# Weight low-part split moved from the GpSimd engine to the Vector engine across all phases

A Trainium2 kernel in raw Bass, reviewed for correctness before it was run.

## The reference

~~~python
import jax, jax.numpy as jnp
from jax import lax
import numpy as np
D_MODEL = 1024
BATCH = 1
SEQ = 512
DEPTH = 1
HEAD_DIM = 64
N_HEADS_A = 8
N_KV_A = 2
N_HEADS_B = 8
N_KV_B = 2
WIDTH_A = N_HEADS_A * HEAD_DIM
WIDTH_B = N_HEADS_B * HEAD_DIM
MIX_WIDTH = WIDTH_A + WIDTH_B
Q_BLOCK = 128
WINDOW = 128
GRID_W = 64
ROPE_THETA = 10000.0
EPS = 1e-6
D_FF = ((8 * D_MODEL + 3 * 256 - 1) // (3 * 256)) * 256
IN_COLS = (N_HEADS_A + 2 * N_KV_A + N_HEADS_B + 2 * N_KV_B) * HEAD_DIM
SPLITS = tuple(int(s) for s in np.cumsum([WIDTH_A, N_KV_A * HEAD_DIM, N_KV_A * HEAD_DIM,
                                           WIDTH_B, N_KV_B * HEAD_DIM])[:])
def rms_norm(x, g):
    xf = x.astype(jnp.float32)
    y = xf * lax.rsqrt(jnp.mean(xf * xf, axis=-1, keepdims=True) + EPS)
    return (y * g.astype(jnp.float32)).astype(x.dtype)
def apply_rope(x, ang):
    cos = jnp.cos(ang)[None, :, None, :].astype(x.dtype)
    sin = jnp.sin(ang)[None, :, None, :].astype(x.dtype)
    x1, x2 = jnp.split(x, 2, axis=-1)
    return jnp.concatenate([x1 * cos - x2 * sin, x2 * cos + x1 * sin], axis=-1)
def global_attention(q, k, v):
    B, S, Hq, D = q.shape
    Hkv = k.shape[2]
    G = Hq // Hkv
    nb = S // Q_BLOCK
    qb = q.reshape(B, nb, Q_BLOCK, Hkv, G, D).transpose(1, 0, 2, 3, 4, 5)
    scale = D ** -0.5
    def one_block(qi):
        s = jnp.einsum('bqkgd,bskd->bkgqs', qi, k).astype(jnp.float32) * scale
        p = jax.nn.softmax(s, axis=-1).astype(v.dtype)
        return jnp.einsum('bkgqs,bskd->bqkgd', p, v)
    o = lax.map(one_block, qb)
    return o.transpose(1, 0, 2, 3, 4, 5).reshape(B, S, Hq * D)
def window_attention(q, k, v, sink):
    B, S, Hq, D = q.shape
    Hkv = k.shape[2]
    G = Hq // Hkv
    nb = S // Q_BLOCK
    C = 3 * Q_BLOCK
    qb = q.reshape(B, nb, Q_BLOCK, Hkv, G, D)
    pad = ((0, 0), (Q_BLOCK, Q_BLOCK), (0, 0), (0, 0))
    kp = jnp.pad(k, pad).reshape(B, nb + 2, Q_BLOCK, Hkv, D)
    vp = jnp.pad(v, pad).reshape(B, nb + 2, Q_BLOCK, Hkv, D)
    kb = jnp.concatenate([kp[:, :-2], kp[:, 1:-1], kp[:, 2:]], axis=2)
    vb = jnp.concatenate([vp[:, :-2], vp[:, 1:-1], vp[:, 2:]], axis=2)
    scale = D ** -0.5
    s = jnp.einsum('bnqkgd,bnckd->bnkgqc', qb, kb).astype(jnp.float32) * scale
    blk = jnp.arange(nb)[:, None, None]
    qpos = blk * Q_BLOCK + jnp.arange(Q_BLOCK)[None, :, None]
    kpos = (blk - 1) * Q_BLOCK + jnp.arange(C)[None, None, :]
    valid = (jnp.abs(kpos - qpos) <= WINDOW) & (kpos >= 0) & (kpos < S)
    s = jnp.where(valid[None, :, None, None], s, -jnp.inf)
    sink_l = sink.astype(jnp.float32).reshape(1, 1, Hkv, G, 1, 1)
    m = jnp.maximum(jnp.max(s, axis=-1, keepdims=True), sink_l)
    e = jnp.exp(s - m)
    den = jnp.sum(e, axis=-1, keepdims=True) + jnp.exp(sink_l - m)
    p = (e / den).astype(v.dtype)
    o = jnp.einsum('bnkgqc,bnckd->bnqkgd', p, vb)
    return o.reshape(B, S, Hq * D)
def first_inputs(seed: int = 0) -> dict:
    key = jax.random.key(seed)
    ks = jax.random.split(key, 16)
    f32 = jnp.float32
    def gain(k, n):
        return 1.0 + 0.05 * jax.random.normal(k, (DEPTH, n), f32)
    def dense(k, fan_in, fan_out):
        return jax.random.normal(k, (DEPTH, fan_in, fan_out), f32) * fan_in ** -0.5
    return {
        "x": jax.random.normal(ks[0], (BATCH, SEQ, D_MODEL), f32),
        "norm_mix_pre": gain(ks[1], D_MODEL),
        "w_in": dense(ks[2], D_MODEL, IN_COLS),
        "q_norm_a": gain(ks[3], HEAD_DIM),
        "k_norm_a": gain(ks[4], HEAD_DIM),
        "sink_b": 0.5 * jax.random.normal(ks[5], (DEPTH, N_HEADS_B), f32),
        "group_norm_a": gain(ks[6], WIDTH_A),
        "group_norm_b": gain(ks[7], WIDTH_B),
        "w_out": dense(ks[8], MIX_WIDTH, D_MODEL),
        "norm_mix_post": gain(ks[9], D_MODEL),
        "norm_ffn_pre": gain(ks[10], D_MODEL),
        "w_gate": dense(ks[11], D_MODEL, D_FF),
        "w_up": dense(ks[12], D_MODEL, D_FF),
        "w_down": dense(ks[13], D_FF, D_MODEL),
        "norm_ffn_post": gain(ks[14], D_MODEL),
    }
def first_block(x, norm_mix_pre, w_in, q_norm_a, k_norm_a, sink_b, group_norm_a, group_norm_b,
              w_out, norm_mix_post, norm_ffn_pre, w_gate, w_up, w_down, norm_ffn_post):
    B, S, _ = x.shape
    rows = S // GRID_W
    t = jnp.arange(S, dtype=jnp.float32)
    row = jnp.broadcast_to(jnp.arange(rows, dtype=jnp.float32)[:, None], (rows, GRID_W)).reshape(S)
    col = jnp.broadcast_to(jnp.arange(GRID_W, dtype=jnp.float32)[None, :], (rows, GRID_W)).reshape(S)
    ax_pairs = HEAD_DIM // 4
    freq_ax = ROPE_THETA ** (-jnp.arange(ax_pairs, dtype=jnp.float32) / ax_pairs)
    ang_axial = jnp.concatenate([row[:, None] * freq_ax[None, :], col[:, None] * freq_ax[None, :]], axis=-1)
    n_pairs = HEAD_DIM // 2
    freq_1d = ROPE_THETA ** (-jnp.arange(n_pairs, dtype=jnp.float32) / n_pairs)
    ang_1d = t[:, None] * freq_1d[None, :]
    for l in range(DEPTH):
        h = rms_norm(x, norm_mix_pre[l])
        proj = h @ w_in[l]
        qa, ka, va, qb, kb, vb = jnp.split(proj, SPLITS, axis=-1)
        qa = apply_rope(rms_norm(qa.reshape(B, S, N_HEADS_A, HEAD_DIM), q_norm_a[l]), ang_axial)
        ka = apply_rope(rms_norm(ka.reshape(B, S, N_KV_A, HEAD_DIM), k_norm_a[l]), ang_axial)
        va = va.reshape(B, S, N_KV_A, HEAD_DIM)
        out_a = global_attention(qa, ka, va)
        qb = apply_rope(qb.reshape(B, S, N_HEADS_B, HEAD_DIM), ang_1d)
        kb = apply_rope(kb.reshape(B, S, N_KV_B, HEAD_DIM), ang_1d)
        vb = vb.reshape(B, S, N_KV_B, HEAD_DIM)
        out_b = window_attention(qb, kb, vb, sink_b[l])
        mixed = jnp.concatenate([rms_norm(out_a, group_norm_a[l]),
                                 rms_norm(out_b, group_norm_b[l])], axis=-1) @ w_out[l]
        x = x + rms_norm(mixed, norm_mix_post[l])
        h = rms_norm(x, norm_ffn_pre[l])
        f = (jax.nn.silu(h @ w_gate[l]) * (h @ w_up[l])) @ w_down[l]
        x = x + rms_norm(f, norm_ffn_post[l])
    return x
CHUNK = 64
MIX_WIDTH_2 = D_MODEL
ATTN_WIDTH = MIX_WIDTH_2 // 2
N_HEADS = 8
HEAD_DIM_2 = ATTN_WIDTH // N_HEADS
POOL_WIDTH = MIX_WIDTH_2 - ATTN_WIDTH
POOL_WINDOWS = (2, 4, 8, 16)
N_POOL_GROUPS = len(POOL_WINDOWS)
POOL_GROUP = POOL_WIDTH // N_POOL_GROUPS
IN_WIDTH = 3 * ATTN_WIDTH + N_HEADS + POOL_WIDTH
D_FF_2 = -(-(8 * D_MODEL) // (3 * 256)) * 256
def rmsnorm(x, g):
    xf = x.astype(jnp.float32)
    y = xf * lax.rsqrt(jnp.mean(xf * xf, axis=-1, keepdims=True) + EPS)
    return (y * g.astype(jnp.float32)).astype(x.dtype)
def forgetting_attention(q, k, v, log_f):
    S, Dh = q.shape[2], q.shape[3]
    c = jnp.cumsum(log_f, axis=-1)
    qf = q.astype(jnp.float32) * (Dh ** -0.5)
    kf = k.astype(jnp.float32)
    vf = v.astype(jnp.float32)
    outs = []
    for i in range(S // Q_BLOCK):
        q0, q1 = i * Q_BLOCK, (i + 1) * Q_BLOCK
        logits = jnp.einsum('bhqd,bhkd->bhqk', qf[:, :, q0:q1], kf[:, :, :q1])
        logits = logits + c[:, :, q0:q1, None] - c[:, :, None, :q1]
        t_pos = jnp.arange(q0, q1)[:, None]
        s_pos = jnp.arange(q1)[None, :]
        logits = jnp.where(s_pos <= t_pos, logits, -jnp.inf)
        p = jax.nn.softmax(logits, axis=-1)
        outs.append(jnp.einsum('bhqk,bhkd->bhqd', p, vf[:, :, :q1]))
    return jnp.concatenate(outs, axis=2).astype(q.dtype)
def multiscale_pool(u, w_pool, pool_scale):
    B, S, C = u.shape
    uf = u.astype(jnp.float32)
    cs = jnp.concatenate([jnp.zeros((B, 1, C), jnp.float32), jnp.cumsum(uf, axis=1)], axis=1)
    t = jnp.arange(S)
    groups = []
    for g, w in enumerate(POOL_WINDOWS):
        lo, hi = g * POOL_GROUP, (g + 1) * POOL_GROUP
        start = jnp.maximum(t + 1 - w, 0)
        csg = cs[:, :, lo:hi]
        window_sum = csg[:, 1:] - csg[:, start]
        count = (t + 1 - start).astype(jnp.float32)[None, :, None]
        groups.append(window_sum / count - uf[:, :, lo:hi])
    pooled = jnp.stack(groups, axis=2)
    mixed = jnp.einsum('bsgc,gcd->bsgd', pooled, w_pool.astype(jnp.float32)).reshape(B, S, C)
    return (mixed * pool_scale.astype(jnp.float32)).astype(u.dtype)
def second_inputs(seed: int = 0) -> dict:
    key = jax.random.key(seed)
    ks = jax.random.split(key, 13)
    f32 = jnp.float32
    nrm = lambda k, shape, scale: jax.random.normal(k, shape, f32) * scale
    return {
        "x": jax.random.normal(ks[0], (BATCH, SEQ, D_MODEL), f32),
        "norm1_g": 1.0 + nrm(ks[1], (DEPTH, D_MODEL), 0.05),
        "w_in": nrm(ks[2], (DEPTH, D_MODEL, IN_WIDTH), D_MODEL ** -0.5),
        "b_forget": 2.0 + nrm(ks[3], (DEPTH, N_HEADS), 0.5),
        "w_pool": nrm(ks[4], (DEPTH, N_POOL_GROUPS, POOL_GROUP, POOL_GROUP), POOL_GROUP ** -0.5),
        "pool_scale": 1.0 + nrm(ks[5], (DEPTH, POOL_WIDTH), 0.1),
        "w_out": nrm(ks[6], (DEPTH, MIX_WIDTH_2, D_MODEL), MIX_WIDTH_2 ** -0.5),
        "norm2_g": 1.0 + nrm(ks[7], (DEPTH, D_MODEL), 0.05),
        "w_gate": nrm(ks[8], (DEPTH, D_MODEL, D_FF_2), D_MODEL ** -0.5),
        "w_up": nrm(ks[9], (DEPTH, D_MODEL, D_FF_2), D_MODEL ** -0.5),
        "w_down": nrm(ks[10], (DEPTH, D_FF_2, D_MODEL), D_FF_2 ** -0.5),
        "final_g": 1.0 + nrm(ks[11], (D_MODEL,), 0.05),
    }
def second_block(x, norm1_g, w_in, b_forget, w_pool, pool_scale, w_out, norm2_g, w_gate, w_up, w_down, final_g):
    B, S, _ = x.shape
    for layer in range(DEPTH):
        h = rmsnorm(x, norm1_g[layer])
        proj = jnp.einsum('bsd,de->bse', h, w_in[layer])
        a0 = ATTN_WIDTH
        q = proj[..., 0:a0]
        k = proj[..., a0:2 * a0]
        v = proj[..., 2 * a0:3 * a0]
        f_logit = proj[..., 3 * a0:3 * a0 + N_HEADS]
        u = proj[..., 3 * a0 + N_HEADS:]
        to_heads = lambda t: t.reshape(B, S, N_HEADS, HEAD_DIM_2).transpose(0, 2, 1, 3)
        log_f = jax.nn.log_sigmoid(f_logit.astype(jnp.float32) + b_forget[layer].astype(jnp.float32))
        log_f = log_f.transpose(0, 2, 1)
        attn = forgetting_attention(to_heads(q), to_heads(k), to_heads(v), log_f)
        attn = attn.transpose(0, 2, 1, 3).reshape(B, S, ATTN_WIDTH)
        pool = multiscale_pool(u, w_pool[layer], pool_scale[layer])
        mixed = jnp.concatenate([attn, pool], axis=-1)
        x = x + jnp.einsum('bse,ed->bsd', mixed, w_out[layer])
        h2 = rmsnorm(x, norm2_g[layer])
        gate = jnp.einsum('bsd,df->bsf', h2, w_gate[layer])
        up = jnp.einsum('bsd,df->bsf', h2, w_up[layer])
        x = x + jnp.einsum('bsf,fd->bsd', jax.nn.silu(gate) * up, w_down[layer])
    return rmsnorm(x, final_g)
def setup_inputs(seed=0):
    out = dict(first_inputs(seed))
    for name, value in second_inputs(seed + 1).items():
        if name != "x":
            out[name + "_2"] = value
    return out
def reference(
    x, norm_mix_pre, w_in, q_norm_a, k_norm_a, sink_b, group_norm_a, group_norm_b, w_out,
    norm_mix_post, norm_ffn_pre, w_gate, w_up, w_down, norm_ffn_post, norm1_g_2, w_in_2,
    b_forget_2, w_pool_2, pool_scale_2, w_out_2, norm2_g_2, w_gate_2, w_up_2, w_down_2,
    final_g_2,
):
    x = first_block(
        x, norm_mix_pre, w_in, q_norm_a, k_norm_a, sink_b, group_norm_a, group_norm_b, w_out,
        norm_mix_post, norm_ffn_pre, w_gate, w_up, w_down, norm_ffn_post,
    )
    return second_block(
        x, norm1_g_2, w_in_2, b_forget_2, w_pool_2, pool_scale_2, w_out_2, norm2_g_2, w_gate_2,
        w_up_2, w_down_2, final_g_2,
    )
_drawn_inputs = setup_inputs
def setup_inputs(seed=0):
    import zlib
    import numpy as np
    out = dict(_drawn_inputs(seed))
    spreads = {}
    factors = {'sink_b': 8.0}
    for name, (base, spread) in spreads.items():
        noise = np.random.default_rng([zlib.crc32(name.encode()), seed]).standard_normal(out[name].shape)
        drawn = base * np.exp(spread * noise) if base else spread * noise
        out[name] = __import__('jax').numpy.asarray(drawn.astype(out[name].dtype))
    for name, factor in factors.items():
        out[name] = (out[name] * factor).astype(out[name].dtype)
    return out
~~~

## The kernel before

This version passed the check below.

Parts that the change does not touch are left out, as marked.

~~~python
from contextlib import ExitStack
import numpy as np
import concourse.bass as bass
from concourse import mybir
F32 = mybir.dt.float32
F32R = mybir.dt.float32r
BF16 = mybir.dt.bfloat16
ACT = mybir.ActivationFunctionType
ALU = mybir.AluOpType
P = 128
S = 512
D = 1024
KT = D // P
HD = 64
HALF = HD // 2
QB = S // P
FF = 2816
FT = FF // P
EPS = 1e-6
SCALE = HD ** -0.5
ROPE_THETA = 10000.0
WINDOWS = (2, 4, 8, 16)
MASKED = -1e30
RING = 4
CH = 8
IN1_VECTOR = 6
SPLIT = 5
PR = 4
PT = 3
TURN = 7
VALUES = 9
VECTOR_LAST, GPSIMD_LAST = (0, 1, 2, 3, 4), (5, 6, 7)
DOWN = (8, 8, 6)
# ... lines 34 to 37 left out
PHASES = [("in1", len(IN1), 1), ("out1", KT, 1), ("gu1", 2 * FT, 1), ("down1", KT, len(DOWN)),
# ... lines 39 to 45 left out
CHUNKS = _c
COLS = {}
# ... lines 48 to 53 left out
NCOLS = _o
NMATS = 5
# ... lines 56 to 64 left out
def build(nc, x_in, w_in, wpool_in, cols_in, mats_in, rope_in, out):
    ctx = ExitStack()
    with ctx:
        def sem(name):
            return ctx.enter_context(nc.semaphore(name))
        base = (nc.sbuf_base + 31) // 32 * 32
        KB = 1024
# ... lines 72 to 141 left out
        banks = [ctx.enter_context(nc.psum_tensor(f"bank{i}", [P, S], F32)) for i in range(8)]
# ... lines 143 to 181 left out
        x_final_g = sem("x_final_gpsimd")
        def over_chunks(eng, lo, hi, step):
            a, b = -(-lo // RING) * RING, hi // RING * RING
            if b - a < 2 * RING:
                a = b = hi
            for c in range(lo, a):
                step(0, c, c % RING)
            if b > a:
                with eng.Fori(0, (b - a) // RING) as i:
                    for j in range(RING):
                        step(i, a + j, j)
            for c in range(b, hi):
                step(0, c, c % RING)
        def act_split(act, c, i=0, per=RING):
            if c >= CHUNKS:
                return
            j = c % RING
            act.wait_ge(loaded[j], (16 * per // RING) * i + 16 * (c // RING + 1))
            if c >= RING:
                act.wait_ge(used, per * i + (c + 1 - RING))
            act.activation(wh[:, j, :, :], raw[:, j, :, :], ACT.Copy).then_inc(high_split, 1)
        def slot_wait(eng, c):
            eng.wait_ge(low_split, c + 1)
        class InPhase:
            def __init__(self, name, tiles, norm, h, kh, kl, vh, vl):
                self.name, self.tiles, self.norm, self.h = name, tiles, norm, h
                self.kh, self.kl, self.vh, self.vl = kh, kl, vh, vl
                self.c0, self.t0 = CHUNK0[name], TILE0[name]
                self.swapped = sem(name + "_swapped")
                self.sq_ready = sem(name + "_head_squares")
                self.aux = sem(name + "_aux")
                self.rh_ready = sem(name + "_head_ln")
                self.rh_exped = sem(name + "_head_rms")
                self.worked = sem(name + "_worked")
                self.fin = Split(name + "_split")
                self.mix = Split(name + "_pool_split")
                self.log = sem(name + "_log")
                self.rotated = sem(name + "_rotated")
                self.scaled = sem(name + "_scaled")
                n = len(tiles)
                self.roped = [m for m in range(n) if "rope" in tiles[m][0]]
                self.normed = [m for m in range(n) if tiles[m][0] == "norm_rope"]
                self.exp_slot = self.normed[-1] + 2 if self.normed else None
                self.lag = {m: 1 if tiles[m][0] == "plain" else
                            self.exp_slot + 1 + self.normed.index(m) - m if tiles[m][0] == "norm_rope" else 2
                            for m in range(n)}
                self.fins = [m for s in range(n + 3) for m in range(n) if m + self.lag[m] == s]
# ... lines 229 to 245 left out
            def aux_index(self, what):
                return self.aux_order.index(what)
            def aux_bank(self, what):
                return banks[4 + self.aux_index(what) % 2]
# ... lines 250 to 293 left out
        EARLY = [(k, j) for k in range(SPLIT) for j in range(4)] + [(k, 0) for k in range(SPLIT, KT)]
        START = [(k, j) for a, b in ((0, 4), (4, 6), (6, 8)) for j in range(2) for k in range(a, b)]
# ... lines 296 to 305 left out
        def pe_in(pe, ph):
            n = len(ph.tiles)
            for m in range(n + 4):
# ... lines 309 to 319 left out
                for what in ph.aux_at[m]:
                    kind, tile = what
                    a = ph.aux_index(what)
                    if a >= 2:
# ... lines 324 to 326 left out
                        elif k2 == "norm_rope":
                            pe.wait_ge(ph.rh_ready, ph.normed.index(t2) + 1)
                        elif k2 == "v":
                            pe.wait_ge(ph.fin.low, ph.fin_count(t2))
# ... lines 331 to 337 left out
                    elif kind == "norm_rope":
                        pe.wait_ge(ph.sq_ready, ph.normed.index(tile) + 1)
                        pe.matmul(bank[:, :], headmean[:, :], squares[ph.normed.index(tile) % 2][:, :], start=True, stop=True).then_inc(ph.aux, 1)
                    elif kind == "v":
                        pe.wait_ge(bank_read, ph.t0 + tile + 1)
# ... lines 343 to 353 left out
        def aux_count(ph, what):
            return len([w for w in ph.aux_order[:ph.aux_index(what) + 1] if w[0] != "sumsq"])
        def vec_in(v, ph):
            n = len(ph.tiles)
            finished = 0
            for m in range(n + 5):
                if finished:
                    v.wait_ge(ph.fin.low, finished)
                if m < n:
                    kind = ph.tiles[m][0]
                    if m >= 2 and ph.tiles[m - 2][0] == "pool":
                        v.wait_ge(ph.worked, ph.worked_order_count(m - 2))
                    rows = slice(0, 8) if kind == "forget" else slice(0, P)
                    v.wait_ge(used, ph.c0 + m + 1)
                    if m == 0:
                        v.wait_ge(ph.norm.ready, 1)
                    if m >= 2 and ph.tiles[m - 2][0] == "v":
                        v.wait_ge(ph.aux, aux_count(ph, ("v", m - 2)))
                    if m >= 2 and ph.tiles[m - 2][0] == "norm_rope":
                        v.wait_ge(ph.sq_ready, ph.normed.index(m - 2) + 1)
                    v.tensor_tensor(ta[rows, m % 2, :], banks[(ph.t0 + m) % 4][rows, :], rstd[rows, :], ALU.mult)\
                        .then_inc(bank_read, 1)
                    if ph is in1 and m < IN1_VECTOR:
                        c = ph.c0 + m + RING
                        v.wait_ge(high_split, c)
                        v.wait_ge(loaded[c % RING], 16 * (c // RING + 1))
                        v.tensor_copy(wh[:, c % RING, :, :], raw[:, c % RING, :, :]).then_inc(high_split, 1)
                if 0 <= m - 1 < n:
                    vec_work(v, ph, m - 1)
                for f in range(n):
                    if f + ph.lag[f] == m:
                        vec_finish(v, ph, f)
                        finished += 1
                if 0 <= m - 4 < n and ph.tiles[m - 4][0] == "pool":
                    g = ph.tiles[m - 4][2]
                    v.wait_ge(ph.mix.high, g + 1)
                    v.scalar_tensor_tensor(ml[:, 4 + g, :], ph.aux_bank(("pool", m - 4))[:, :], col("pool_scale", g),
                                           mh[:, 4 + g, :].bitcast(F32), ALU.mult, ALU.subtract).then_inc(ph.mix.low, 1)
        def vec_work(v, ph, m):
            kind, what, i = ph.tiles[m]
            r = m % 2
            if kind in ("rope", "norm_rope"):
                v.wait_ge(bank_read, ph.t0 + m + 1)
                if ph.roped.index(m) == 0:
                    v.wait_ge(rope_loaded, 16)
                table = 0 if kind == "norm_rope" else 2
                if kind == "norm_rope":
                    ins = v.scalar_tensor_tensor(tb[:, r, :], ta[:, r, :], col("k_norm" if what == "k" else "q_norm"),
                                                 rope[:, table, :], ALU.mult, ALU.mult)
                else:
                    ins = v.tensor_tensor(tb[:, r, :], ta[:, r, :], rope[:, table, :], ALU.mult)
                v.wait_ge(ph.swapped, 4 * (ph.roped.index(m) + 1))
                link(v, "v", ins)
                link(v, "v", v.tensor_tensor(sw[:, r, :], sw[:, r, :], rope[:, table + 1, :], ALU.mult))
                if kind == "rope":
                    v.tensor_tensor(tb[:, r, :], tb[:, r, :], sw[:, r, :], ALU.add).then_inc(ph.worked, 1)
                else:
                    idx = ph.normed.index(m)
                    v.tensor_tensor(nrope[:, idx, :], tb[:, r, :], sw[:, r, :], ALU.add).then_inc(ph.rotated, 1)
                    v.wait_ge(ph.rotated, idx + 1)
            elif kind == "pool":
                if ph.pools.index(m):
                    v.wait_ge(ph.worked, ph.worked_order_count(ph.pools[ph.pools.index(m) - 1]))
                v.wait_ge(bank_read, ph.t0 + m + 1)
                w = WINDOWS[i]
                src, step = ta[:, r, :], 1
                dst = [tb, sw]
                turn = 0
                while step < w:
                    o = dst[turn][:, r, :]
                    v.tensor_copy(o[:, 0:step], src[:, 0:step]).then_inc(v_link, 1)
                    links["v"] += 1
                    link(v, "v", v.tensor_tensor(o[:, step:S], src[:, step:S], src[:, 0:S - step], ALU.add))
                    src, step, turn = o, 2 * step, 1 - turn
                v.tensor_tensor(acc[:, 0:w], src[:, 0:w], cols[:, COLS["inv_count"]:COLS["inv_count"] + w], ALU.mult)\
                    .then_inc(v_link, 1)
                links["v"] += 1
                link(v, "v", v.scalar_tensor_tensor(tb[:, r, w:S], src[:, w:S], 1.0 / w, ta[:, r, w:S], ALU.mult, ALU.subtract))
                v.tensor_tensor(tb[:, r, 0:w], acc[:, 0:w], ta[:, r, 0:w], ALU.subtract).then_inc(ph.worked, 1)
            elif kind == "forget":
                v.wait_ge(bank_read, ph.t0 + m + 1)
                z, l, c = ta[0:8, r, :], sw[0:8, r, :], tb[0:8, r, :]
                link(v, "v", v.tensor_scalar(z, z, col("b_forget", 0, slice(0, 8)), None, ALU.add))
                v.scalar_tensor_tensor(l, z, -1.0, z, ALU.mult, ALU.max).then_inc(ph.log, 1)
                v.wait_ge(ph.log, 3)
                link(v, "v", v.tensor_scalar(z, z, 0.0, None, ALU.min))
                link(v, "v", v.tensor_tensor_scan(c, z, l, 0.0, ALU.add, ALU.subtract))
                v.tensor_scalar(c, c, -1.0 / SCALE, None, ALU.mult).then_inc(ph.worked, 1)
        def vec_finish(v, ph, m):
            kind, what, i = ph.tiles[m]
# ... lines 444 to 471 left out
            else:
                src = tb[:, r, :]
            v.tensor_tensor(low, src, high.bitcast(F32), ALU.subtract).then_inc(ph.fin.low, 1)
        def act_in(act, ph):
            n = len(ph.tiles)
            for m in range(n + 5):
                if m == 0:
                    act_rstd(act, ph.norm, ph.aux_bank(("sumsq", -1)), rstd, D)
                if m < n:
# ... lines 481 to 489 left out
                    if kind == "norm_rope":
                        idx = ph.normed.index(m)
                        if idx >= 2:
                            act.wait_ge(ph.aux, aux_count(ph, ("norm_rope", ph.normed[idx - 2])))
                        act.activation(squares[idx % 2][:, :], ta[:, r, :], ACT.Square).then_inc(ph.sq_ready, 1)
                if m - 1 >= 0 and m - 1 < n and ph.tiles[m - 1][0] == "forget":
                    l = sw[0:8, (m - 1) % 2, :]
# ... lines 497 to 505 left out
                if m == ph.exp_slot:
                    act.wait_ge(ph.rh_ready, len(ph.normed))
                    for idx in range(len(ph.normed)):
                        act.activation(nrms[:, idx, :], nrms[:, idx, :], ACT.Exp, scale=-0.5).then_inc(ph.rh_exped, 1)
                for f in range(n):
                    if f + ph.lag[f] == m:
                        act_finish(act, ph, f)
                if m < n and (ph is in2 or m >= IN1_VECTOR):
                    if ph is in1 and m == IN1_VECTOR:
                        act.wait_ge(high_split, ph.c0 + m + RING)
                    act_split(act, ph.c0 + m + RING)
                if 0 <= m - 4 < n and ph.tiles[m - 4][0] == "pool":
# ... lines 518 to 521 left out
        def act_finish(act, ph, m):
# ... lines 523 to 538 left out
            elif kind == "norm_rope":
                act.wait_ge(ph.scaled, ph.normed.index(m) + 1)
                src = nrope[:, ph.normed.index(m), :]
            else:
# ... lines 543 to 583 left out
        def pe_scores(pe, at, n):
# ... lines 585 to 587 left out
            if n == 0:
                pe.wait_ge(bank_read, ph.t0 + len(ph.tiles))
            if j == 0:
                m = max(ph.fin_count(tile_of(ph, "q", qt)), ph.fin_count(tile_of(ph, "k", kt)))
# ... lines 592 to 614 left out
        def pe_turn(pe, at, n):
            kind = at.heads[n // 4][0]
            kb, s = n % 4, n // 4
            q0, q1 = query_range(kind, kb)
            pe.wait_ge(at.normed, 4 * s + q1)
            if n == 0 or n == 1:
                pe.wait_ge(at.ph.fin.low, len(at.ph.tiles))
                if at.ph.pools:
                    pe.wait_ge(at.ph.mix.low, len(at.ph.pools))
            if n >= 2:
                pe.wait_ge(at.pt.low, n - 1)
# ... lines 626 to 644 left out
        def vec_attention(v, at, extra):
            for n in range(at.n + VALUES + 1):
                if n < at.n:
# ... lines 648 to 655 left out
                    v.tensor_scalar(pr[:, s % PR, j, lo * P:hi * P], banks[n % 4][:, lo * P:hi * P], -SCALE, init,
                                    ALU.mult, ALU.min, accum_out=negm[:, c]).then_inc(at.maxed, 1)
                if TURN <= n < at.n + TURN:
                    k = n - TURN
                    q0, q1 = query_range(at.heads[k // 4][0], k % 4)
                    v.wait_ge(at.pt.high, k + 1)
                    v.tensor_tensor(ptl[:, k % PT, q0 * P:q1 * P], banks[4 + k % 2][:, q0 * P:q1 * P],
                                    pth[:, k % PT, q0 * P:q1 * P].bitcast(F32), ALU.subtract).then_inc(at.pt.low, 1)
                if 1 <= n <= at.n:
                    k = n - 1
# ... lines 666 to 684 left out
        def act_attention(act, at, extra):
            for n in range(at.n + VALUES + 1):
# ... lines 687 to 694 left out
                if n < at.n:
                    kind, qt, par, kt, vt, aux = at.heads[n // 4]
                    j, s = n % 4, n // 4
                    lo, hi = key_range(kind, j)
                    c = slice(n % 8, n % 8 + 1)
                    act.wait_ge(at.maxed, n + 1)
                    p = pr[:, s % PR, j, lo * P:hi * P]
                    act.activation(p, p, ACT.Exp, bias=negm[:, c], scale=-1.0, accum_out=rsum[:, c]).then_inc(at.exped, 1)
                    if kind == "window" and j == QB - 1:
# ... lines 704 to 714 left out
        def pool_attention(g, at):
            for n in range(at.n):
                kind = at.heads[n // 4][0]
                lo, hi = key_range(kind, n % 4)
                p = pr[:, (n // 4) % PR, n % 4, lo * P:hi * P]
                g.wait_ge(at.inverted, n + 1)
                g.tensor_scalar(p, p, rden[:, n % 8:n % 8 + 1], 1.0, ALU.mult, ALU.mult).then_inc(at.normed, 1)
        def act_square(act, norm, k, src, ring=sw):
            if k >= 2:
                act.wait_ge(norm.added, k - 1)
            act.activation(ring[:, k % 2, :], src, ACT.Square).then_inc(norm.squared, 1)
        def add_square(eng, norm, k, dst, ring=sw):
            eng.wait_ge(norm.squared, k + 1)
            if k == 0:
                eng.tensor_copy(dst[:, :], ring[:, 0, :]).then_inc(norm.added, 1)
            else:
                eng.wait_ge(norm.added, k)
                eng.tensor_tensor(dst[:, :], dst[:, :], ring[:, k % 2, :], ALU.add).then_inc(norm.added, 1)
        def vec_take(v, name, per, norm, mixed):
            c0, t0 = CHUNK0[name], TILE0[name]
            for d in range(KT):
                v.wait_ge(norm.squared, d + 1)
                v.tensor_copy(mixed[:, d, :], banks[(t0 + d) % 4][:, :]).then_inc(bank_read, 1)
                if d < KT - 1:
                    add_square(v, norm, d, acc)
        def act_take(act, name, per, norm, mixed):
            for d in range(KT):
                for p in range(per):
                    if (name, d, p) != ("down1", 0, 0):
                        act_split(act, CHUNK0[name] + per * d + p + RING)
                act.wait_ge(used, CHUNK0[name] + per * (d + 1))
                act_square(act, norm, d, banks[(TILE0[name] + d) % 4][:, :])
        def vec_post(v, norm, mixed, post, x_new, h, pre):
            v.wait_ge(norm.ready, 1)
            for k in range(KT + 1):
                if k < KT:
                    link(v, "v", v.scalar_tensor_tensor(ta[:, k % 2, :], mixed[:, k, :], col(post, k), rstd[:, :],
                                                        ALU.mult, ALU.mult))
                    v.tensor_tensor(xres[:, k, :], xres[:, k, :], ta[:, k % 2, :], ALU.add).then_inc(x_new, 1)
                if k >= 1:
                    vec_h_low(v, k - 1, h, pre)
        def vec_h_low(v, k, h, pre):
            v.wait_ge(h.high, k + 1)
            v.scalar_tensor_tensor(hl[:, k, :], xres[:, k, :], col(pre, k), hh[:, k, :].bitcast(F32),
                                   ALU.mult, ALU.subtract).then_inc(h.low, 1)
        def act_h(act, k, x_new, h, pre, norm, before=0):
            act.wait_ge(x_new, before + k + 1)
            act.activation(hh[:, k, :], xres[:, k, :], ACT.Copy, scale=col(pre, k)).then_inc(h.high, 1)
            act_square(act, norm, k, xres[:, k, :])
        class GateUp:
            def __init__(self, name):
                self.c0, self.t0 = CHUNK0[name], TILE0[name]
                self.silu = sem(name + "_silu")
                self.product = sem(name + "_product")
                self.up = sem(name + "_up")
                self.hidden = Split(name + "_hidden")
        gu1, gu2 = GateUp("gu1"), GateUp("gu2")
        def pe_gate_up(pe, gu, h, norm):
            def group(i):
                for j in range(4):
                    slot = (gu.c0 + j) % RING
                    pe.wait_ge(low_split, 4 * i + gu.c0 + j + 1)
                    bank_free(pe, gu.t0 + j, i)
                    products(pe, banks[(gu.t0 + j) % 4], slot, range(KT), hh, hl, 0, True, True).then_inc(used, 1)
            first_group(pe, gu.c0, gu.t0, h, EARLY)
            rest_of_first_group(pe, gu.c0, gu.t0, 1)
            sum_squares(pe, norm, KT, acc, banks[5])
            for j in (2, 3):
                rest_of_first_group(pe, gu.c0, gu.t0, j)
            with pe.Fori(1, FT // 2) as i:
                group(i)
        def vec_gate_up(v, gu, norm):
            v.wait_ge(norm.ready, 1)
            with v.Fori(0, FT // 2) as i:
                for r in range(2):
                    f = 2 * i + r
                    v.wait_ge(used, gu.c0 + 4 * i + 2 * r + 1)
                    v.tensor_tensor(ta[:, r, :], banks[(gu.t0 + 2 * r) % 4][:, :], rstd[:, :], ALU.mult).then_inc(bank_read, 1)
                    v.wait_ge(used, gu.c0 + 4 * i + 2 * r + 2)
                    v.tensor_tensor(sw[:, r, :], banks[(gu.t0 + 2 * r + 1) % 4][:, :], rstd[:, :], ALU.mult)\
                        .then_inc(bank_read, 1)
                    v.wait_ge(gu.silu, f + 1)
                    v.wait_ge(bank_read, gu.t0 + 4 * i + 2 * r + 2)
                    v.tensor_tensor(tb[:, r, :], tb[:, r, :], sw[:, r, :], ALU.mult).then_inc(gu.product, 1)
                    v.wait_ge(gu.hidden.high, f + 1)
                    v.tensor_tensor(gl[:, f, :], tb[:, r, :], gh[:, f, :].bitcast(F32), ALU.subtract)\
                        .then_inc(gu.hidden.low, 1)
        def act_gate_up(act, gu):
            with act.Fori(0, FT // 2) as i:
                for r in range(2):
                    f = 2 * i + r
                    act.wait_ge(bank_read, gu.t0 + 4 * i + 2 * r + 1)
                    act.activation(tb[:, r, :], ta[:, r, :], ACT.Silu).then_inc(gu.silu, 1)
                    act.wait_ge(gu.product, f + 1)
                    act_split(act, gu.c0 + RING + 2 * r + 1, i)
                    act.activation(gh[:, f, :], tb[:, r, :], ACT.Copy).then_inc(gu.hidden.high, 1)
                    act_split(act, gu.c0 + RING + 2 * r + 2, i)
        def pe_down(pe, name, gu):
            c0, t0 = CHUNK0[name], TILE0[name]
            per = len(DOWN)
            with pe.Fori(0, KT // 4) as i:
                for d in range(4):
                    bank_free(pe, t0 + d, i)
                    k0 = 0
                    for p in range(per):
                        cj = per * d + p
                        slot = (c0 + cj) % RING
                        pe.wait_ge(low_split, c0 + 4 * per * i + cj + 1)
                        pe.wait_ge(gu.hidden.low, k0 + DOWN[p])
                        products(pe, banks[(t0 + d) % 4], slot, range(DOWN[p]), gh, gl, k0, p == 0, p == per - 1)\
                            .then_inc(used, 1)
                        k0 += DOWN[p]
        def pe_out_tile(pe, name, k, first, ready):
            c0, t0 = CHUNK0[name], TILE0[name]
            ready()
            for j in range(4):
# ... lines 831 to 834 left out
        def pe_out(pe, name, order, ready, done=0, between=None):
            c0, t0 = CHUNK0[name], TILE0[name]
            for n in range(done, 6):
                if n == 2 and between:
# ... lines 839 to 856 left out
        def vec_group_scale(v, norm, g, i, src, r):
# ... lines 858 to 860 left out
            if i >= 2:
                v.wait_ge(mixsplit1.low, k - 1)
            v.scalar_tensor_tensor(ta[:, i % 2, :], src[:, i, :], col("group", k), r[:, :], ALU.mult, ALU.mult)\
                .then_inc(group_scaled, 1)
        def vec_group_low(v, g, i):
            k = 4 * g + i
            v.wait_ge(mixsplit1.high, k + 1)
            v.tensor_tensor(ml[:, k, :], ta[:, i % 2, :], mh[:, k, :].bitcast(F32), ALU.subtract).then_inc(mixsplit1.low, 1)
        def act_group_norm(act, g, i):
            k = 4 * g + i
# ... lines 871 to 875 left out
        SUM_A = at1.n
        block = ctx.enter_context(nc.Block())
        @block.sync
        def _(sp):
            sp.dma_start(cols[:, :], cols_in).then_inc(cols_loaded, 16)
            for i in range(4):
                sp.dma_start(raw[:, i, :, :], w_in[i]).then_inc(loaded[i], 16)
                sp.dma_start(xres[:, 2 * i:2 * i + 2, :], x_in[:, 2 * i:2 * i + 2, :]).then_inc(x_loaded[i], 16)
            sp.dma_start(ones[:, :], mats_in[1]).then_inc(mats_loaded, 16)
            sp.dma_start(ident[:, :], mats_in[0]).then_inc(mats_loaded, 16)
            sp.dma_start(headmean[:, :], mats_in[2]).then_inc(mats_loaded, 16)
            sp.dma_start(mats_raw[:, :, :], mats_in[3:5].rearrange("m p n -> p m n")).then_inc(masks_loaded, 16)
            sp.dma_start(rope[:, :, :], rope_in).then_inc(rope_loaded, 16)
            def load(i, c, j):
                sp.wait_ge(low_split, RING * i + c + 1 - RING)
                src = w_in[c] if isinstance(i, int) else w_in[bass.ds(RING * i + c, 1), :, :, :].rearrange("o p k n -> (o p) k n")
                sp.dma_start(raw[:, j, :, :], src).then_inc(loaded[j], 16)
            over_chunks(sp, RING, CHUNKS, load)
            for k in (0, 1, 5, 2, 3, 6, 4, 7):
                if k in VECTOR_LAST:
                    sp.wait_ge(x_final, VECTOR_LAST.index(k) + 1)
                else:
                    sp.wait_ge(x_final_g, GPSIMD_LAST.index(k) + 1)
                sp.dma_start(out[:, k, :], final[:, k, :]).then_inc(out_stored, 16)
            sp.wait_ge(out_stored, 16 * KT)
        @block.gpsimd
        def _(g):
            def split(i, c, j):
                g.wait_ge(high_split, RING * i + c + 1)
                g.tensor_tensor(wl[:, j, :, :], raw[:, j, :, :], wh[:, j, :, :].bitcast(F32), ALU.subtract)\
                    .then_inc(low_split, 1)
            def split_until(lo, name):
                over_chunks(g, lo, CHUNK0[name] + RING, split)
                return CHUNK0[name] + RING
            for c in range(RING + len(IN1)):
                step = c - RING - in1.exp_slot
                for idx in range(max(0, 2 * step - 1), min(2 * step + 1, len(in1.normed))):
                    g.wait_ge(in1.rotated, idx + 1)
                    g.wait_ge(in1.rh_exped, idx + 1)
                    g.tensor_tensor(nrope[:, idx, :], nrope[:, idx, :], nrms[:, idx, :], ALU.mult).then_inc(in1.scaled, 1)
                split(0, c, c % RING)
            c = RING + len(IN1)
            pool_attention(g, at1)
            c = split_until(c, "gu1")
            for k in range(KT):
                add_square(g, n_fp, k, acc)
            c = split_until(c, "in2")
            for k in range(KT):
                add_square(g, n_in2, k, acc)
            c = split_until(c, "out2")
            pool_attention(g, at2)
            over_chunks(g, c, CHUNKS, split)
            g.wait_ge(n_fin.ready, 1)
            for k in GPSIMD_LAST:
                g.wait_ge(x_gained, k + 1)
                g.tensor_tensor(final[:, k, :], final[:, k, :], rstd[:, :], ALU.mult).then_inc(x_final_g, 1)
        @block.scalar
        def _(act):
            act.wait_ge(cols_loaded, 16)
            for k in range(KT):
                if k % 2 == 0:
                    act_split(act, k // 2)
                act.wait_ge(x_loaded[k // 2], 16)
                act.activation(hh[:, k, :], xres[:, k, :], ACT.Copy, scale=col("mix_pre", k)).then_inc(h_in1.high, 1)
                act_square(act, n_x, k, xres[:, k, :])
            act.wait_ge(mats_loaded, 48)
            act.wait_ge(masks_loaded, 16)
            act.activation(identb[:, :], ident[:, :], ACT.Copy).then_inc(consts_ready, 1)
            act.activation(causal[:, :], mats_raw[:, 0, :], ACT.Copy).then_inc(consts_ready, 1)
            act.activation(wleft[:, :], mats_raw[:, 1, :], ACT.Copy).then_inc(consts_ready, 1)
# ... lines 946 to 966 left out
            for k in range(KT):
                act_h(act, k, x_new1, h_ffn1, "ffn_pre", n_fp)
            act_split(act, CHUNK0["gu1"] + RING)
            act_rstd(act, n_fp, banks[5], rstd, D)
            act_gate_up(act, gu1)
            act_take(act, "down1", len(DOWN), n_fo, mixed2)
            act_rstd(act, n_fo, banks[4], rstd, D)
            act.wait_ge(used, CHUNK0["in2"])
            act.dma_start(wp[:, :, :], wpool_in).then_inc(wpool_loaded, 16)
            for k in range(KT):
# ... lines 977 to 980 left out
            act_attention(act, at2, {})
            for k in range(KT):
                act_split(act, CHUNK0["out2"] + k + RING)
                act_h(act, k, bank_read, h_ffn2, "norm2", n_f2, TILE0["out2"])
            act_split(act, CHUNK0["gu2"] + RING)
            act_rstd(act, n_f2, banks[5], rstd, D)
            act_gate_up(act, gu2)
            for k in range(KT):
                for p in range(len(DOWN)):
                    if (k, p) != (0, 0):
                        act_split(act, CHUNK0["down2"] + len(DOWN) * k + p + RING)
                act.wait_ge(bank_read, TILE0["down2"] + k + 1)
                act_square(act, n_fin, k, xres[:, k, :])
                act.activation(final[:, k, :], xres[:, k, :], ACT.Copy, scale=col("final", k)).then_inc(x_gained, 1)
            act_rstd(act, n_fin, banks[4], rstd, D)
        @block.vector
        def _(v):
            for k in range(KT):
                vec_h_low(v, k, h_in1, "mix_pre")
                if k >= 1:
                    add_square(v, n_x, k - 1, acc)
            add_square(v, n_x, KT - 1, acc)
            vec_in(v, in1)
            extra = {}
            for i in range(4):
                for kind, norm, dst, ring in (("full", n_ga, acc, sw), ("window", n_gb, rstd, tb)):
                    if (kind, i) != ("window", 3):
                        extra.setdefault(taken_by(kind, i)[0], []).append(
                            lambda i=i, norm=norm, dst=dst, ring=ring: add_square(v, norm, i, dst, ring))
            for i in range(4):
                extra.setdefault(SUM_A + 5 + i, []).append(lambda i=i: vec_group_scale(v, n_ga, 0, i, oa, rh))
                extra[SUM_A + 5 + i].append(lambda i=i: vec_group_low(v, 0, i))
            vec_attention(v, at1, extra)
            add_square(v, n_gb, 3, rstd, tb)
            for i in range(5):
                if i < 4:
                    vec_group_scale(v, n_gb, 1, i, ob, acc)
                if i >= 1:
                    vec_group_low(v, 1, i - 1)
            vec_take(v, "out1", 1, n_mp, mixed1)
            vec_post(v, n_mp, mixed1, "mix_post", x_new1, h_ffn1, "ffn_pre")
            vec_gate_up(v, gu1, n_fp)
            vec_take(v, "down1", len(DOWN), n_fo, mixed2)
            vec_post(v, n_fo, mixed2, "ffn_post", x_new2, h_in2, "norm1")
            v.memset(cs[:, :].bitcast(F32), 0.0).then_inc(cs_zeroed, 1)
            v.wait_ge(wpool_split.high, 1)
            v.tensor_tensor(wpl[:, :, :], wp[:, :, :], wph[:, :, :].bitcast(F32), ALU.subtract).then_inc(wpool_split.low, 1)
            vec_in(v, in2)
            vec_attention(v, at2, {})
            for k in range(KT):
                v.wait_ge(used, CHUNK0["out2"] + k + 1)
                v.tensor_tensor(xres[:, k, :], banks[(TILE0["out2"] + k) % 4][:, :], xres[:, k, :], ALU.add).then_inc(bank_read, 1)
                v.wait_ge(bank_read, TILE0["out2"] + k + 1)
                vec_h_low(v, k, h_ffn2, "norm2")
                add_square(v, n_f2, k, acc)
            vec_gate_up(v, gu2, n_f2)
            for k in range(KT):
                v.wait_ge(used, CHUNK0["down2"] + len(DOWN) * (k + 1))
                v.tensor_tensor(xres[:, k, :], banks[(TILE0["down2"] + k) % 4][:, :], xres[:, k, :], ALU.add).then_inc(bank_read, 1)
                if k < KT - 1:
                    add_square(v, n_fin, k, acc)
            v.wait_ge(n_fin.ready, 1)
            for k in VECTOR_LAST:
                v.wait_ge(x_gained, k + 1)
                v.tensor_tensor(final[:, k, :], final[:, k, :], rstd[:, :], ALU.mult).then_inc(x_final, 1)
        @block.tensor
        def _(pe):
            pe_in(pe, in1)
            pe.wait_ge(consts_ready, 5)
            def sum_a():
                pe.wait_ge(at1.maxed, at1.n)
                sum_squares(pe, n_ga, 4, acc, banks[0])
            extra = {SUM_A: [sum_a]}
            extra[at1.n + 8] = [lambda: pe_out_tile(pe, "out1", 0, True, lambda: pe.wait_ge(mixsplit1.low, 1))]
            pe_attention(pe, at1, extra)
            pe.wait_ge(at1.pt.low, at1.n)
            pe_out(pe, "out1", list(range(8)), lambda k: pe.wait_ge(mixsplit1.low, k + 1),
                   1, lambda: sum_squares(pe, n_gb, 4, rstd, banks[5]))
            sum_squares(pe, n_mp, KT - 1, acc, banks[4], sw[:, (KT - 1) % 2, :])
            pe_gate_up(pe, gu1, h_ffn1, n_fp)
            pe_down(pe, "down1", gu1)
            sum_squares(pe, n_fo, KT - 1, acc, banks[4], sw[:, (KT - 1) % 2, :])
            pe_in(pe, in2)
            pe_attention(pe, at2, {})
            pe_out(pe, "out2", [4, 5, 6, 7, 0, 1, 2, 3], lambda k: k < 4 and pe.wait_ge(at2.o.low, 2 * k + 2))
            pe_gate_up(pe, gu2, h_ffn2, n_f2)
            pe_down(pe, "down2", gu2)
            sum_squares(pe, n_fin, KT - 1, acc, banks[4], sw[:, (KT - 1) % 2, :])
def _tiles(w, columns=None):
    if columns is not None:
        w = w[:, columns]
    k, n = w.shape
    return w.reshape(k // P, P, n // P, P).transpose(2, 1, 0, 3)
def _pairs(i):
    return list(range(i * HD, i * HD + HD)) + list(range((i + 4) * HD, (i + 4) * HD + HD))
def _per_feature(v):
    return v.reshape(-1, P).T
def kernel(**inputs):
    import numpy as _np
# ... lines 1080 to 1106 left out
    put("q_norm", _np.tile(a["q_norm_a"][0], 2)[:, None])
    put("k_norm", _np.tile(a["k_norm_a"][0], 2)[:, None])
# ... lines 1109 to 1139 left out
    args = [nc.dram_tensor(n, v.shape, mybir.dt.from_np(v.dtype), kind="ExternalInput").ap() for n, v in arrays.items()]
    out = nc.dram_tensor("out_t", (P, KT, S), F32, kind="ExternalOutput").ap()
# ... lines 1142 to 1146 left out
~~~

## The change

Each weight chunk is split into a rounded high part and a low residue before the matmuls use it. The change takes the residue subtraction `wl = raw - wh` off GpSimd and gives it to the Vector engine through a new helper, `vec_split`. Its calls sit next to the points where the high parts are made, in the same chunk order. GpSimd keeps only the head-norm scaling, the attention normalisation, two square sums and the last output tiles.

~~~diff
--- before.py
+++ after.py
@@ -199,8 +199,15 @@
             act.wait_ge(loaded[j], (16 * per // RING) * i + 16 * (c // RING + 1))
             if c >= RING:
                 act.wait_ge(used, per * i + (c + 1 - RING))
             act.activation(wh[:, j, :, :], raw[:, j, :, :], ACT.Copy).then_inc(high_split, 1)
+        def vec_split(v, c, i=0):
+            if c >= CHUNKS:
+                return
+            j = c % RING
+            v.wait_ge(high_split, RING * i + c + 1)
+            v.tensor_tensor(wl[:, j, :, :], raw[:, j, :, :], wh[:, j, :, :].bitcast(F32), ALU.subtract)\
+                .then_inc(low_split, 1)
         def slot_wait(eng, c):
             eng.wait_ge(low_split, c + 1)
         class InPhase:
             def __init__(self, name, tiles, norm, h, kh, kl, vh, vl):
@@ -377,8 +384,9 @@
                         c = ph.c0 + m + RING
                         v.wait_ge(high_split, c)
                         v.wait_ge(loaded[c % RING], 16 * (c // RING + 1))
                         v.tensor_copy(wh[:, c % RING, :, :], raw[:, c % RING, :, :]).then_inc(high_split, 1)
+                    vec_split(v, ph.c0 + m + RING)
                 if 0 <= m - 1 < n:
                     vec_work(v, ph, m - 1)
                 for f in range(n):
                     if f + ph.lag[f] == m:
@@ -732,8 +740,11 @@
                 eng.tensor_tensor(dst[:, :], dst[:, :], ring[:, k % 2, :], ALU.add).then_inc(norm.added, 1)
         def vec_take(v, name, per, norm, mixed):
             c0, t0 = CHUNK0[name], TILE0[name]
             for d in range(KT):
+                for p in range(per):
+                    if (name, d, p) != ("down1", 0, 0):
+                        vec_split(v, c0 + per * d + p + RING)
                 v.wait_ge(norm.squared, d + 1)
                 v.tensor_copy(mixed[:, d, :], banks[(t0 + d) % 4][:, :]).then_inc(bank_read, 1)
                 if d < KT - 1:
                     add_square(v, norm, d, acc)
@@ -783,8 +794,9 @@
                 rest_of_first_group(pe, gu.c0, gu.t0, j)
             with pe.Fori(1, FT // 2) as i:
                 group(i)
         def vec_gate_up(v, gu, norm):
+            vec_split(v, gu.c0 + RING)
             v.wait_ge(norm.ready, 1)
             with v.Fori(0, FT // 2) as i:
                 for r in range(2):
                     f = 2 * i + r
@@ -795,11 +807,13 @@
                         .then_inc(bank_read, 1)
                     v.wait_ge(gu.silu, f + 1)
                     v.wait_ge(bank_read, gu.t0 + 4 * i + 2 * r + 2)
                     v.tensor_tensor(tb[:, r, :], tb[:, r, :], sw[:, r, :], ALU.mult).then_inc(gu.product, 1)
+                    vec_split(v, gu.c0 + RING + 2 * r + 1, i)
                     v.wait_ge(gu.hidden.high, f + 1)
                     v.tensor_tensor(gl[:, f, :], tb[:, r, :], gh[:, f, :].bitcast(F32), ALU.subtract)\
                         .then_inc(gu.hidden.low, 1)
+                    vec_split(v, gu.c0 + RING + 2 * r + 2, i)
         def act_gate_up(act, gu):
             with act.Fori(0, FT // 2) as i:
                 for r in range(2):
                     f = 2 * i + r
@@ -899,33 +913,18 @@
                 sp.dma_start(out[:, k, :], final[:, k, :]).then_inc(out_stored, 16)
             sp.wait_ge(out_stored, 16 * KT)
         @block.gpsimd
         def _(g):
-            def split(i, c, j):
-                g.wait_ge(high_split, RING * i + c + 1)
-                g.tensor_tensor(wl[:, j, :, :], raw[:, j, :, :], wh[:, j, :, :].bitcast(F32), ALU.subtract)\
-                    .then_inc(low_split, 1)
-            def split_until(lo, name):
-                over_chunks(g, lo, CHUNK0[name] + RING, split)
-                return CHUNK0[name] + RING
-            for c in range(RING + len(IN1)):
-                step = c - RING - in1.exp_slot
-                for idx in range(max(0, 2 * step - 1), min(2 * step + 1, len(in1.normed))):
-                    g.wait_ge(in1.rotated, idx + 1)
-                    g.wait_ge(in1.rh_exped, idx + 1)
-                    g.tensor_tensor(nrope[:, idx, :], nrope[:, idx, :], nrms[:, idx, :], ALU.mult).then_inc(in1.scaled, 1)
-                split(0, c, c % RING)
-            c = RING + len(IN1)
+            for idx in range(len(in1.normed)):
+                g.wait_ge(in1.rotated, idx + 1)
+                g.wait_ge(in1.rh_exped, idx + 1)
+                g.tensor_tensor(nrope[:, idx, :], nrope[:, idx, :], nrms[:, idx, :], ALU.mult).then_inc(in1.scaled, 1)
             pool_attention(g, at1)
-            c = split_until(c, "gu1")
             for k in range(KT):
                 add_square(g, n_fp, k, acc)
-            c = split_until(c, "in2")
             for k in range(KT):
                 add_square(g, n_in2, k, acc)
-            c = split_until(c, "out2")
             pool_attention(g, at2)
-            over_chunks(g, c, CHUNKS, split)
             g.wait_ge(n_fin.ready, 1)
             for k in GPSIMD_LAST:
                 g.wait_ge(x_gained, k + 1)
                 g.tensor_tensor(final[:, k, :], final[:, k, :], rstd[:, :], ALU.mult).then_inc(x_final_g, 1)
@@ -995,8 +994,10 @@
             act_rstd(act, n_fin, banks[4], rstd, D)
         @block.vector
         def _(v):
             for k in range(KT):
+                if k % 2 == 0:
+                    vec_split(v, k // 2)
                 vec_h_low(v, k, h_in1, "mix_pre")
                 if k >= 1:
                     add_square(v, n_x, k - 1, acc)
             add_square(v, n_x, KT - 1, acc)
@@ -1029,13 +1030,17 @@
             vec_attention(v, at2, {})
             for k in range(KT):
                 v.wait_ge(used, CHUNK0["out2"] + k + 1)
                 v.tensor_tensor(xres[:, k, :], banks[(TILE0["out2"] + k) % 4][:, :], xres[:, k, :], ALU.add).then_inc(bank_read, 1)
+                vec_split(v, CHUNK0["out2"] + k + RING)
                 v.wait_ge(bank_read, TILE0["out2"] + k + 1)
                 vec_h_low(v, k, h_ffn2, "norm2")
                 add_square(v, n_f2, k, acc)
             vec_gate_up(v, gu2, n_f2)
             for k in range(KT):
+                for p in range(len(DOWN)):
+                    if (k, p) != (0, 0):
+                        vec_split(v, CHUNK0["down2"] + len(DOWN) * k + p + RING)
                 v.wait_ge(used, CHUNK0["down2"] + len(DOWN) * (k + 1))
                 v.tensor_tensor(xres[:, k, :], banks[(TILE0["down2"] + k) % 4][:, :], xres[:, k, :], ALU.add).then_inc(bank_read, 1)
                 if k < KT - 1:
                     add_square(v, n_fin, k, acc)
~~~

## The check

The check is the build for the chip, then a run in the instruction-level simulator with its race detector on. The run must end, and the outputs must be finite and agree with the reference within bounds. The ways it can end:

A. it passes
B. a data race: two accesses to the same memory (SBUF, PSUM or DRAM) that nothing orders, a PSUM bank conflict among them
C. a semaphore race: a wait that different increments can meet, or an increment or clear that is not ordered with a wait and can change what the wait sees
D. deadlock or hang: instructions wait on each other for ever, whether the build finds the cycle, the simulator stops, or the run times out
E. NaN or inf turns up in an output or on the way
F. wrong values: finite, but they differ from the reference by more than the check allows
G. a read of memory that was never written or still holds another tile's data, or an access out of bounds
H. the build refuses the kernel: no space, an operand or instruction that the hardware rules do not allow, or a check of the builder such as low-precision accumulation
I. the chip stops the program with an error

## The review, before the run

**Coverage of chunks.** From the tile widths, `in1` has 12 chunks, `out1` 8, `gu1` 44, `down1` 24, `in2` 17, `out2` 8, `gu2` 44 and `down2` 24. The phases start at 0, 12, 20, 64, 88, 105, 113 and 157, for 181 in total.

The Vector calls cover:
- 0–3 in the prologue and 4–15 in `vec_in(in1)`.
- 16–23 in `vec_take("out1")`.
- 24, then 25–68, in `vec_gate_up`.
- 69–91 in `vec_take("down1")` and 92–108 in `vec_in(in2)`.
- 109–116 in the out2 loop.
- 117, then 118–161, in the second gate/up.
- 162–180 at the end, where `if c >= CHUNKS: return` drops the excess.

Each chunk appears once and in order, and `low_split` has one incrementing engine.

**Slot reuse.** `wl[:, j]` is rewritten only after `high_split >= c+1`. That high part waited for `used >= c+1-RING`, so the PE has finished with the slot. For the chunks Vector rounds itself, `v.wait_ge(used, ph.c0 + m + 1)` gives the same bound. SP reloads `raw` only after `low_split`. These are safe.

**GpSimd remainder.** `rotated` and `rh_exped` still guard `nrope`. The `acc` sums still start from `norm.squared`, which follows `x_new` and so the previous `ready`. This is safe.

**New blocking of Vector on Scalar.** Vector used to run free of `high_split`, apart from its own six copies. Now every `vec_split` of a chunk that Scalar rounds stops the in-order Vector stream until Scalar has rounded that chunk. Each call therefore needs a check that Scalar reaches its `act_split` without needing later Vector work.

- **Prologue:** Scalar rounds chunk k//2 before `act_square(k)`, which needs only `added >= k-1`. Safe.
- **`vec_take`:** `act_split` for step d comes before `act_square(d)`, which needs only earlier adds. Safe.
- **Gate/up:** Scalar's first split follows `product`, which Vector has already issued. The second needs `used >= c0+4i+3`, or `c0+4i+5` for r=1. The PE can reach both with chunks already split and banks already read. At i=10, chunk 68 needs chunk 64 used, and `hidden.low >= 8` already holds. Safe.
- **`in1`, m ≥ 6:** the finishes due at slot m need `worked` or `rotated` from Vector iterations before m. Safe.
- **`in2`, the iteration after the forget tile:** not safe.

**The forget tile.** Let it be tile f and m = f+1. In Vector iteration m the order is the bank read, then `vec_split(v, ph.c0 + m + RING)`, then `vec_work(v, ph, m - 1)`. The split waits for `high_split >= 88+m+5`.

Scalar has supplied 88+m+4 by the end of its iteration m-1. It gives the missing one with `act_split(act, ph.c0 + m + RING)`, near the end of its iteration m.

Earlier in that iteration Scalar enters `if m - 1 >= 0 and m - 1 < n and ph.tiles[m - 1][0] == "forget"`. It handles `l = sw[0:8, (m - 1) % 2, :]` there. Vector makes that `l` in the forget branch of `vec_work(m - 1)`, with `.then_inc(ph.log, 1)`, and then waits for `ph.log >= 3`. The other two increments must come from Scalar's block, so that block must first wait for Vector's.

Vector therefore waits on `high_split` before producing `log`, while Scalar waits on `log` before producing `high_split`. No other engine increments `high_split` at that point. Before the change GpSimd did the residue, so Vector went straight on to `vec_work`.

The cycle needs f+1 < n, since `vec_split` sits under `if m < n`. The `IN2` list is not shown. Reference column order puts four pool tiles after forget, and an early forget tile fails too. Only a forget tile placed last escapes.

**Other classes.** The operand shapes and arithmetic are the same as on GpSimd, so numerics and build legality look unchanged. The place that deserves least trust is `vec_split` ahead of `vec_work` in `vec_in(in2)`.

Chances: A 10%, B 2%, C 1%, D 84%, E 0.5%, F 1%, G 0.5%, H 1%, I 0%.

Forecast: D

## The result

The version deadlocked.

~~~text
DeadlockException: Deadlock detected!
simulate(): machine quiescent with 28 timeline(s) still parked — deadlock:
  core 0 I-1350: parked on SemWait { wait: SyncWait { sync_type: semaphore, id: 196, ant_name: Some("in2_log"), wait_mode: sem_ge_imm, wait_value: Some(1), wait_reg: None }, receive_overhead_ns: 8 }
  core 0 I-1352: parked on DeviceAcquire { device: Engine { engine: Activation, component: WAIT_STAGE }, role: OTHER, parts: DeviceParts { mask: 65535, mode: 0 } }
  core 0 I-1354: parked on DeviceAcquire { device: Engine { engine: Activation, component: WAIT_STAGE }, role: OTHER, parts: DeviceParts { mask: 65535, mode: 0 } }
  core 0 I-1356: parked on DeviceAcquire { device: Engine { engine: Activation, component: WAIT_STAGE }, role: OTHER, parts: DeviceParts { mask: 65535, mode: 0 } }
  core 0 I-2883: parked on SemWait { wait: SyncWait { sync_type: semaphore, id: 114, ant_name: Some("weights_high_split"), wait_mode: sem_ge_imm, wait_value: Some(102), wait_reg: None }, receive_overhead_ns: 7 }
  core 0 I-2885: parked on DeviceAcquire { device: Engine { engine: DVE, component: WAIT_STAGE }, role: OTHER, parts: DeviceParts { mask: 65535, mode: 0 } }
  core 0 I-2887: parked on DeviceAcquire { device: Engine { engine: DVE, component: WAIT_STAGE }, role: OTHER, parts: DeviceParts { mask: 65535, mode: 0 } }
  core 0 I-2889: parked on DeviceAcquire { device: Engine { engine: DVE, component: WAIT_STAGE }, role: OTHER, parts: DeviceParts { mask: 65535, mode: 0 } }
  core 0 I-2891: parked on DeviceAcquire { device: Engine { engine: DVE, component: WAIT_STAGE }, role: OTHER, parts: DeviceParts { mask: 65535, mode: 0 } }
  core 0 I-2893: parked on DeviceAcquire { device: Engine { engine: DVE, component: WAIT_STAGE }, role: OTHER, parts: DeviceParts { mask: 65535, mode: 0 } }
  core 0 I-2895: parked on DeviceAcquire { device: Engine { engine: DVE, component: WAIT_STAGE }, role: OTHER, parts: DeviceParts { mask: 65535, mode: 0 } }
  core 0 I-2897: parked on DeviceAcquire { device: Engine { engine: DVE, component: WAIT_STAGE }, role: OTHER, parts: DeviceParts { mask: 65535, mode: 0 } }
  core 0 I-379: parked on SemWait { wait: SyncWait { sync_type: semaphore, id: 216, ant_name: Some("at2_inverted"), wait_mode: sem_ge_imm, wait_value: Some(1), wait_reg: None }, receive_overhead_ns: 35 }
  core 0 I-381: parked on DeviceAcquire { device: Engine { engine: Pool, component: WAIT_STAGE }, role: OTHER, parts: DeviceParts { mask: 65535, mode: 0 } }
[cut]
~~~

## The repair

A later version passed the same check. Against the failing version:

~~~diff
--- before.py
+++ after.py
@@ -379,25 +379,26 @@
                     if m >= 2 and ph.tiles[m - 2][0] == "norm_rope":
                         v.wait_ge(ph.sq_ready, ph.normed.index(m - 2) + 1)
                     v.tensor_tensor(ta[rows, m % 2, :], banks[(ph.t0 + m) % 4][rows, :], rstd[rows, :], ALU.mult)\
                         .then_inc(bank_read, 1)
                     if ph is in1 and m < IN1_VECTOR:
                         c = ph.c0 + m + RING
                         v.wait_ge(high_split, c)
                         v.wait_ge(loaded[c % RING], 16 * (c // RING + 1))
                         v.tensor_copy(wh[:, c % RING, :, :], raw[:, c % RING, :, :]).then_inc(high_split, 1)
-                    vec_split(v, ph.c0 + m + RING)
                 if 0 <= m - 1 < n:
                     vec_work(v, ph, m - 1)
                 for f in range(n):
                     if f + ph.lag[f] == m:
                         vec_finish(v, ph, f)
                         finished += 1
+                if m < n:
+                    vec_split(v, ph.c0 + m + RING)
                 if 0 <= m - 4 < n and ph.tiles[m - 4][0] == "pool":
                     g = ph.tiles[m - 4][2]
                     v.wait_ge(ph.mix.high, g + 1)
                     v.scalar_tensor_tensor(ml[:, 4 + g, :], ph.aux_bank(("pool", m - 4))[:, :], col("pool_scale", g),
                                            mh[:, 4 + g, :].bitcast(F32), ALU.mult, ALU.subtract).then_inc(ph.mix.low, 1)
         def vec_work(v, ph, m):
             kind, what, i = ph.tiles[m]
             r = m % 2
             if kind in ("rope", "norm_rope"):
~~~

## Which parts matter

Each of these was run through the same check:

- only the part of the repair at lines 388 to 388 (from `vec_split(v, ph.c0 + m + RING)`) of the failing version: deadlocked, as before
- only the part of the repair at lines 395 to 395 (from `if 0 <= m - 4 < n and ph.tiles[m - 4][0] == "pool":`) of the failing version: failed with a data race ("RaceCondition: Single-core race (core 0) / WRITE(wl_54) without proper synchronization with prior op WRITE(wl_54) which is DVE instruction #23, but this WRITE is only synchronized with DVE instructions through #22. / Prior Instruction I-1862 : DVE TensorTensor wait:S[weights_high_split]>=5 out=[dt.float32r@wl_54_set:[[4096, 128], [1, 1024]]] in=[dt.float32@raw_52_set:[[4096, 128], [1, 1024]], dt.float32@wh_53_set:[[4096, 128], [1, 1024]]] op=AluOpType.subtract  update:S[weights_low_split]++1")

## Why

**The two engines in code order.** In trip m of `vec_in`, Vector reads the bank, then runs the added `vec_split(v, ph.c0 + m + RING)`, and only then `vec_work(v, ph, m - 1)`. `vec_split` begins with `v.wait_ge(high_split, RING * i + c + 1)`; here `i` is 0.

In trip m of `act_in`, Scalar runs the block under `ph.tiles[m - 1][0] == "forget"`, then the finishes, then `act_split(act, ph.c0 + m + RING)`. In this phase that call is the only source of the next `high_split` increment.

**The forget tile.** When tile m-1 is the forget tile, Scalar's block first needs an increment of `ph.log`. That increment comes from `v.scalar_tensor_tensor(l, z, -1.0, z, ALU.mult, ALU.max).then_inc(ph.log, 1)`, inside `vec_work(m - 1)`.

- Vector waits on `high_split` before the line that raises `log`.
- Scalar waits on `log` before the line that raises `high_split`.

Both streams are in order, so neither wait can end.

**The message.** Activation is parked on `in2_log` with `wait_value: Some(1)`. DVE is parked on `weights_high_split` with `wait_value: Some(102)`.

By the phase sizes, `in2` starts at chunk 12 + 8 + 44 + 24 = 88. The 12 comes from the reference's widths, because the `IN1` list is left out. The wait in trip m is for 88 + m + 4 + 1, so 102 gives m = 9. The forget tile is then tile 8 of `in2`, which is inferred because `IN2` is left out too.

The Pool wait on `at2_inverted` is downstream: GpSimd has gone ahead to the second attention, and Vector never gets there. The `WAIT_STAGE` entries are instructions queued behind the three stuck heads, on Activation, DVE and Pool. The printed list is cut, so the states of PE and SP are not seen.

**The repair.** It moves one call. The new `if m < n:` with `vec_split` stands after `vec_work` and after the finishes. Vector now raises `log`, Scalar leaves its block and rounds the chunk, and Vector then meets its `high_split` wait. The order itself is mended, so this is a cure and not a silenced check.

**The two parts run alone.** Neither half is enough.

- Deleting the old call alone still deadlocked. The message is not printed. By the code it is a different starvation: nobody makes the low parts of chunks 4 to 15, and `low_split` stops at 4. SP's load of chunk 8 then waits for 5.
- Adding the new call alone gave a race. Each chunk that `vec_in` splits is then subtracted twice into the same `wl` slot, and in the reported case no wait orders the second DVE write after the first. The prior instruction's wait `S[weights_high_split]>=5` marks chunk 4, which belongs to trip 0 of `in1`. That run therefore stopped before it could reach the forget tile.

**What has nothing to do with it.** The `vec_split` calls in the prologue, `vec_take`, `vec_gate_up`, the out2 loop and the final loop stay as they are in the passing version. So does the removal of GpSimd's split loops.

**Not settled.** Placing the call right after `vec_work`, ahead of the finishes, should also break this cycle, but that was not run. The waits in Scalar's forget block are among the lines left out. Only the wait for `in2_log` to reach 1 is known, from the message.

## On a chip

Yes, the chip would hang too: this is a cycle of semaphore waits in the code, and the Trainium skill's "PSUM — Partial Sum Buffer" page calls the ScalarE and VectorE queues strict FIFO, so no later instruction can slip past to break it. The skill's "Debugging Trainium Hangs" page lists an unsatisfiable set of semaphore waits as a cause of kernel hangs; no chip run is shown.

## The review in hindsight

The review was right in letter and in mechanism. The deciding step was to treat every `vec_split` of a chunk that Scalar rounds as a new point where Vector stops for Scalar, and then to ask whether Scalar reaches its `act_split` without later Vector work; its list of calls does not cover the out2 loop or the final loop. That led to "Vector therefore waits on `high_split` before producing `log`, while Scalar waits on `log` before producing `high_split`."

Its count, a wait for 88+m+5 with 88+m+4 supplied, matches the tool's 102 at m = 9. It also inferred from `v.wait_ge(ph.log, 3)` that Scalar's block must first wait for Vector's single increment, although that block is left out. The tool's `wait_value: Some(1)` on `in2_log` confirms this.

The review did not know where the forget tile stands. It said that any place but the last fails, and tile 8 fits that. The calls it found safe in the prologue, `vec_take` and the gate/up loop are unchanged in the passing version.

## What to carry to other kernels

When a stage moves from one engine to another, the new engine's in-order stream inherits the stage's waits. At each new wait, list what the awaited engine must get through before its increment, and check that none of that needs an increment which stands later in the waiter's own stream. Check rare branches such as a single special tile apart from the common trip. A move is one edit: here the deletion alone still deadlocked, and the addition alone wrote the same buffer twice and raced.
